# A change to a kernel

A Trainium2 kernel in raw Bass. Each change is traced through the code before it is run; then its result is given, and at the end why.

## The inputs

From the reference program:

~~~python
D_MODEL = 2048
BATCH = 1
SEQ = 256
DEPTH = 1
CHUNK = 64
Q_BLOCK = 128
HEAD_DIM = 128
N_HEADS = 4
BRANCH_W = N_HEADS * HEAD_DIM
N_BRANCH = 3
LEFT_CHUNKS = 8
BAND = (LEFT_CHUNKS + 1) * CHUNK
MAX_REL = 128
N_REL = 2 * MAX_REL + 1
QKVG_COLS = N_BRANCH * 4 * BRANCH_W
IN_COLS = QKVG_COLS + N_HEADS + N_BRANCH * D_MODEL
EPS = 1e-6
NEG = -1e30
CTX_LEN = 256
GRID_W = 64
N_DIR = 2
MIX_WIDTH = D_MODEL
GLA_HEADS = 4
GLA_WIDTH = MIX_WIDTH // 2
GLA_DV = GLA_WIDTH // GLA_HEADS
GLA_DK = GLA_DV // 2
GLA_LR = 16
GLA_NORMALIZER = 16.0
MLSTM_HEADS = 4
MLSTM_WIDTH = MIX_WIDTH - GLA_WIDTH
MLSTM_DV = MLSTM_WIDTH // MLSTM_HEADS
MLSTM_DK = MLSTM_DV // 2
D_FF = 128 * ((8 * D_MODEL // 3 + 127) // 128)
CONV_K = 3
PROJ_SIZES = (GLA_HEADS * GLA_DK, GLA_HEADS * GLA_DK, GLA_WIDTH, GLA_WIDTH, GLA_LR,
              MLSTM_HEADS * MLSTM_DK, MLSTM_HEADS * MLSTM_DK, MLSTM_WIDTH, MLSTM_WIDTH,
              N_DIR * 2 * MLSTM_HEADS)
PROJ_WIDTH = sum(PROJ_SIZES)
def setup_inputs(seed=0):
    out = dict(first_inputs(seed))
    for name, value in second_inputs(seed + 1).items():
        if name != "x":
            out[name + "_2"] = value
    return out
def setup_inputs(seed=0):
    import zlib
    import numpy as np
    out = dict(_drawn_inputs(seed))
    spreads = {}
    factors = {'norm_g': 5.242,
     'b_f': 51.096,
     'b_gate': 8.0,
     'qk_norm_g': 8.0,
     'b_mod_2': 18.256,
     'gla_g_norm_2': 26.152,
     'mlstm_g_norm_2': 200.0,
     'conv_b_2': 64.0,
     'ctx_2': 4.028,
     'c_ctx_2': 3.323,
     'g_norm1_2': 6.475,
     'g_norm2_2': 8.0,
     'gla_w_lr_2': 3.074,
     'gla_b_lr_2': 8.0}
    for name, (base, spread) in spreads.items():
        noise = np.random.default_rng([zlib.crc32(name.encode()), seed]).standard_normal(out[name].shape)
        drawn = base * np.exp(spread * noise) if base else spread * noise
        out[name] = __import__('jax').numpy.asarray(drawn.astype(out[name].dtype))
    for name, factor in factors.items():
        out[name] = (out[name] * factor).astype(out[name].dtype)
    return out
~~~

## The kernel

This version passes the check below. Parts that the changes do not touch are left out, as marked.

~~~python
import concourse.bass as bass
from concourse import mybir
import numpy as np
F32 = mybir.dt.float32
F32R = mybir.dt.float32r
I32 = mybir.dt.int32
ROOT_BITS = 0x5F3759DF
ALU = mybir.AluOpType
ACT = mybir.ActivationFunctionType
AX_X = mybir.AxisListType.X
P = 128
T = 256
RT = T // P
D = 2048
KC = D // P
NBLK = 512
UK = 2
# ... lines 18 to 30 left out
GDV = 256
NORMALIZER = 16.0
DC = D // NBLK
# ... lines 34 to 86 left out
def level_constants():
# ... lines 88 to 90 left out
    for d in range(2):
        for lo, hi in GROUPS:
            for key in range(2):
                for size in LEVEL_SIZES[lo:hi]:
                    half = size // 2
                    mid = col // size * size + half
# ... lines 97 to 101 left out
                    cols = t[(t % size >= half) == (d == key)]
                    sums.append(m[:, cols] / NORMALIZER)
# ... lines 104 to 119 left out
MODC = 6 * D
MOD_BLOCKS = 8
# ... lines 122 to 125 left out
SUM_W = 2 * NBLK
FFN_SUMS = (6, 7)
FFN_FIRST = 3
def row_places():
# ... lines 130 to 134 left out
    for j, u in enumerate(at):
# ... lines 136 to 140 left out
def pair_places():
# ... lines 142 to 149 left out
    for j, unit in enumerate(at):
        sums.setdefault(unit, []).append(j)
        sum_loads.setdefault(at[j - 4] + 4 if j >= 4 else 23 + 3 * j, []).append(j)
    return rows, row_loads, sums, sum_loads
def sum_places():
    first = {2: (8 * B_OUT + 13, 20), 3: (8 * B_CTX + 4, 20), 4: (8 * B_CTX + 27, 20), 5: (8 * B_X + 2, 18)}
    ops, loads = {}, {}
    for n, (start, width) in first.items():
        at = [start + j * width // 16 for j in range(16)]
        for j, u in enumerate(at):
# ... lines 160 to 200 left out
def build(nc, a):
# ... lines 202 to 205 left out
    w_hi = at("w_hi", [P, SLOTS, UK, NBLK], F32R, 16)
    w_lo = at("w_lo", [P, SLOTS, UK, NBLK], F32R, 32)
    a_both = at("a_both", [P, KC, 2, T], F32R, 48)
    a_hi, a_lo = a_both[:, :, 0], a_both[:, :, 1]
# ... lines 210 to 217 left out
    x_sb = at("x_sb", [P, RT, D], F32, 113.5)
    xn = at("xn", [P, RT, D], F32, 113.5)
# ... lines 220 to 256 left out
    ctx_sb = at("ctx_sb", [P, RT, D], F32, 129.5)
# ... lines 258 to 260 left out
    xres = at("xres", [P, RT, D], F32, 161.5)
# ... lines 262 to 283 left out
    gates = at("gates", [P, RT, D], F32, 153.5)
# ... lines 285 to 300 left out
    gtb = at("gtb", [P, D], F32, 129.5)
# ... lines 302 to 311 left out
    x2_sb = at("x2_sb", [P, RT, D], F32, 48)
    squares = at("squares", [P, RT, NBLK], F32, 195.5)
    gt2b = at("gt2b", [P, D], F32, 81)
    gfin = at("gfin", [P, D], F32, 72)
# ... lines 316 to 318 left out
    gemm_ps = nc.alloc_psum_tensor("gemm_ps", [P, 2, RT, NBLK], F32)
# ... lines 320 to 322 left out
    def channel_banks(par):
        return (gemm_ps[:, 0], gemm_ps[:, 1]) if par == 0 else (ps[:, 0:2], ps[:, 2:4])
    x1_d = nc.dram_tensor("x1_d", [T, D], F32, kind="Internal").ap().rearrange("(r p) d -> p r d", p=P)
    x2_d = nc.dram_tensor("x2_d", [T, D], F32, kind="Internal").ap().rearrange("(r p) d -> p r d", p=P)
    fold_d = nc.dram_tensor("fold_d", [P, SUM_W], F32, kind="Internal").ap()
    mod_d = nc.dram_tensor("mod_d", [4, 2, MODC], F32, kind="Internal").ap()
# ... lines 329 to 333 left out
    def S(name):
        if name not in sems:
            sems[name] = nc.alloc_semaphore(name)
        return sems[name]
# ... lines 338 to 349 left out
    hi_done, lo_done, used = S("hi_done"), S("lo_done"), S("used")
    evac_act, evac_dve = S("evac_act"), S("evac_dve")
    w_in = a["w_in"].rearrange("o (j p) c -> p (o j) c", p=P)
    w_up = a["w_up"].rearrange("o n (j p) c -> p (o n j) c", p=P)
    w_out = a["w_out"].rearrange("o (j p) c -> p (o j) c", p=P)
    w_mod = a["w_mod_2"].rearrange("o (j p) c -> p (o j) c", p=P)
    w_in2 = a["w_in_2"].rearrange("o (j p) c -> p (o j) c", p=P)
    w_out2 = a["w_out_2"].rearrange("o (j p) c -> p (o j) c", p=P)
    w_up2 = a["w_up_2"].rearrange("o (j p) (s c) -> p (o j) s c", p=P, s=2)
    w_dn = a["w_down_2"].rearrange("o (j p) c -> p (o j) c", p=P)
    xv = a["x"].rearrange("o (r p) d -> p (o r) d", p=P)
    QKVG_COLS = NBR * 4 * BW
    GATE0 = QKVG_COLS + HEADS
    def turned_value(use, g):
        if use in ("x", "ctx"):
            return whole[:, UK * g:UK * g + UK]
        if use == "x1":
            return whole_x1[UK * g // BU][:, UK * g % BU:UK * g % BU + UK]
        return (tmpM if use == "merged" else tmpT)[:, g % 2]
    def columns(q):
        return T if isinstance(q, int) and U_DOWN // SLOTS - BU // SLOTS <= q < U_DOWN // SLOTS else NBLK
    with nc.Block() as block:
        @block.sync
        def _(sp):
            def unit(q, slot, src):
                if not (isinstance(q, int) and q == 0):
                    sp.wait_ge(lo_done, 4 * q + slot + 1 - SLOTS)
                sp.dma_start(raw[:, slot, 0:src.shape[1], 0:src.shape[2]], src).then_inc(raw_in[slot], 16)
            def row_unit(i):
                n, j = i // BU, i % BU
                if j >= SLOTS or n:
                    sp.wait_ge(sum_used, OPS_AHEAD("rows", n) + 2 * UK * (j - SLOTS + 1))
                row, col = UK * j, n * NBLK
                sp.dma_start(mraw[:, j % SLOTS], w_mod[:, row:row + UK, col:col + NBLK]).then_inc(mod_in[j % SLOTS], 16)
            def sum_unit(n, j):
                if j < SLOTS and n == 0:
                    sp.wait_ge(sum_used, OPS_AHEAD("sum", n) - 2 * UK * (SLOTS - 1 - j))
                elif j < SLOTS and n == FFN_SUMS[0]:
                    sp.wait_ge(used, U_FFN + BU)
                else:
                    sp.wait_ge(sum_used, OPS_AHEAD("sum", n) + j + 1 - SLOTS)
                src = w_mod[:, j, bass.ds(MOD_BLOCKS * NBLK + n * SUM_W, SUM_W)]
                dst = mraw_ffn[:, j % SLOTS] if n in FFN_SUMS else mraw[:, j % SLOTS].rearrange("p k c -> p (k c)")
                sp.dma_start(dst, src).then_inc(mod_in[j % SLOTS], 16)
            def units(w, q, col, first=0, count=BU, row=0, mod=None):
                for i in range(count):
                    s = first + i
                    unit(q + s // SLOTS, s % SLOTS, w[:, row + UK * i:row + UK * i + UK, bass.ds(col, NBLK)])
                    if mod:
                        mod(i)
            def fetches(block):
                def of(i):
                    for unit_of in ROW_LOADS.get((block, i), ()):
                        row_unit(unit_of)
# ... lines 404 to 415 stand in the diff
            sp.dma_start(vrows[52:54, :], a["gla_g_norm_2"].rearrange("o (j p) -> (o j) p", p=P)).then_inc(S("vec_in"), 16)
            sp.dma_start(vrows[54:56, :], a["mlstm_g_norm_2"].rearrange("o (j p) -> (o j) p", p=P)).then_inc(S("vec_in"), 16)
            sp.dma_start(vrows[56:72, :], a["c_2"].rearrange("o (j p) -> (o j) p", p=P)).then_inc(S("vec_in"), 16)
            sp.dma_start(vrows[72:88, :], a["c_ctx_2"].rearrange("(j p) -> j p", p=P)).then_inc(S("vec_in"), 16)
            sp.dma_start(rrows[0:HEADS, 0:2 * MAX_REL + 1], a["rel_bias"].rearrange("o h m -> (o h) m")).then_inc(S("vec_in"), 16)
            sp.dma_start(cst[:, P:], a["const"][:, P:]).then_inc(S("const_in"), 16)
            for i in range(SLOTS, BU):
                unit(i // SLOTS, i % SLOTS, w_in[:, UK * i:UK * i + UK, 0:NBLK])
            sp.dma_start(fl[:, 0, 0:HEADS], a["b_f"][0].partition_broadcast(P)).then_inc(S("wf_in"), 16)
            sp.wait_ge(S("wf_zero"), 1)
            sp.dma_start(wf[:, :, 0:HEADS], w_in[:, :, QKVG_COLS:GATE0]).then_inc(S("wf_in"), 16)
            sp.wait_ge(S("rel_ext"), 1)
            sp.dma_start(ext_d, rel_ext).then_inc(S("rel_out"), 16)
            for i in range(SLOTS):
                row_unit(i)
            units(w_in, 2, NBLK, mod=fetches(1))
            sp.wait_ge(S("rel_out"), 16)
            sp.dma_start(ext_rows_d, ext_d.rearrange("h m -> (h m)").partition_broadcast(P)).then_inc(S("rel_out"), 16)
            for b in range(2, 12):
                units(w_in, 2 * b, b * NBLK, mod=fetches(b))
                if b == 2:
                    sp.wait_ge(S("rel_out"), 32)
                    diagonals = bass.AP(tensor=ext_rows_d.tensor, offset=P - 1, ap=[[HEADS * 384 - 1, P], [384, HEADS], [1, T]])
                    sp.dma_start(relb[:], diagonals).then_inc(S("rel_in"), 16)
            bg = a["b_gate"]
            for g in range(DC):
                if g >= 2:
                    sp.wait_ge(biased, g - 1)
                sp.dma_start(gate_bias[g % 2][:, :], bg[0, g * NBLK:(g + 1) * NBLK].partition_broadcast(P)).then_inc(gbias_in, 16)
                b = 12 + g
                units(w_in, 2 * b, GATE0 + g * NBLK, mod=fetches(b))
            for c in range(DC):
                s = UPU * c
                units(w_up, U_UP0 // SLOTS + s // SLOTS, c * NBLK, s % SLOTS, UPU)
            for c in range(DC):
                for j in range(2):
                    sp.wait_ge(biased, DC + 2 * c + j - 1)
                    sp.dma_start(gate_bias[j][:, :], bg[0, (j + 1) * D + c * NBLK:(j + 1) * D + (c + 1) * NBLK].partition_broadcast(P)).then_inc(gbias_in, 16)
                    q = U_PAIRS // SLOTS + 2 * PAIR // SLOTS * c
                    def row_of_pair(first):
                        def of(i):
                            at_unit = 2 * PAIR * c + PAIR * j + first + i
                            for unit_of in PAIR_ROW_LOADS.get(at_unit, ()):
                                row_unit(unit_of)
                            for row in PAIR_SUM_LOADS.get(at_unit, ()):
                                sum_unit(row // KC, row % KC)
                        return of
                    units(w_in, q, GATE0 + (j + 1) * D + c * NBLK, PAIR * j, mod=row_of_pair(0))
                    units(w_up, q, c * NBLK, PAIR * j + BU, UPU, row=4 * (j + 1), mod=row_of_pair(BU))
            for c in range(DC):
                units(w_out, U_OUT // SLOTS + 2 * c, c * NBLK, mod=fetches(B_OUT + c))
            for i, col in enumerate(CTX_COLS):
                units(w_in2, U_CTX // SLOTS + 2 * i, col, mod=fetches(B_CTX + i))
            for i, col in enumerate(X_COLS):
                units(w_in2, U_X // SLOTS + 2 * i, col, mod=fetches(B_X + i))
            for c in range(DC):
                for i in range(BU):
                    row = UK * ((i + BU // 2) % BU)
                    unit(U_OUT2 // SLOTS + 2 * c + i // SLOTS, i % SLOTS, w_out2[:, row:row + UK, c * NBLK:(c + 1) * NBLK])
            def ffn_units(q, f, n, mod=None):
                for i in range(BU):
                    slot = i % SLOTS
                    sp.wait_ge(lo_done, 4 * q + i + 1 - SLOTS)
# ... lines 479 to 490 left out
            with sp.Fori(0, DC // 2) as i:
                for k in range(2):
                    for u in range(DU):
# ... lines 494 to 496 left out
                        unit(q, s % SLOTS, rows)
            for n in range(4):
                rt, cols = n // 2, slice(n % 2 * D // 2, (n % 2 + 1) * D // 2)
# ... lines 500 to 503 left out
                sp.dma_start(out_v[:, rt, cols], x2_sb[:, rt, cols]).then_inc(S("out_in"), 16)
            sp.wait_ge(S("out_in"), 64)
        @block.gpsimd
        def _(pool):
# ... lines 508 to 527 left out
            def sum_folds(n):
                halves(P, 2)
                cols = mod_d[0, 0:1, MOD_BLOCKS * NBLK + n * SUM_W:MOD_BLOCKS * NBLK + (n + 1) * SUM_W]
                folding(cols, fold_d[0:1], add=False)
                folding(cols, fold_d[1:2])
# ... lines 533 to 535 left out
            def gate_bias(part):
                cols = slice(part * D, (part + 1) * D)
                pool.dma_start(mod_d[0, 0:1, cols], a["b_mod_2"][:, cols], accum_op=ALU.add).then_inc(S("row_bias"), 16)
# ... lines 539 to 547 left out
            pool.dma_start(xres[:], xv).then_inc(S("xres_in"), 16)
            for r in range(2):
                for v in range(2):
                    for g in range(4):
                        at_row = 64 * v + 16 * g
                        pool.dma_start(mvr[at_row:at_row + 16, r], mod_d[g, r, v * D:(v + 1) * D].rearrange("(j p) -> j p", p=P)).then_inc(S("mvr_in"), 16)
            pool.dma_start(mvb[:, :], a["b_mod_2"][0, 0:2 * D].rearrange("(j p) -> j p", p=P)).then_inc(S("mvr_in"), 16)
# ... lines 555 to 583 left out
            pool.dma_start(gtb[:], mod_d[0, 0, 2 * D:3 * D].partition_broadcast(P)).then_inc(S("gt1_in"), 16)
# ... lines 585 to 587 left out
            pool.dma_start(mvr[0:32, 0], mod_d[0, 0, 3 * D:5 * D].rearrange("(j p) -> j p", p=P)).then_inc(S("mvr_in2"), 16)
            pool.dma_start(mvb[:, :], a["b_mod_2"][0, 3 * D:5 * D].rearrange("(j p) -> j p", p=P)).then_inc(S("mvr_in2"), 16)
# ... lines 590 to 602 left out
            pool.dma_start(gt2b[:], mod_d[0, 0, 5 * D:6 * D].partition_broadcast(P)).then_inc(S("gt2_in"), 16)
            for n in range(4):
                pool.wait_ge(used, U_DOWN + 5 + 4 * n)
                rt, cols = n // 2, slice(n % 2 * D // 2, (n % 2 + 1) * D // 2)
                pool.dma_start(x2_sb[:, rt, cols], x2_d[:, rt, cols]).then_inc(S("x2_in"), 16)
            pool.dma_start(gfin[:], a["g_final_2"].partition_broadcast(P)).then_inc(S("x2_in"), 16)
        @block.scalar
        def _(act):
            me = Count(act, S("act_own"))
            def arrived(q, ffn):
                if isinstance(q, int):
                    return 16 * (q + 1 + min(max(q + 1 - U_FFN // SLOTS, 0), (U_DOWN - U_FFN) // SLOTS))
                return 16 * (q + 1 + q + 1 - U_FFN // SLOTS) if ffn else 16 * (q + 1)
            def split(q, slot, ffn=False):
                act.wait_ge(raw_in[slot], arrived(q, ffn))
                if not (isinstance(q, int) and q == 0):
                    act.wait_ge(used, 4 * q + slot + 1 - SLOTS)
                n = columns(q)
                act.activation(w_hi[:, slot, :, 0:n], raw[:, slot, :, 0:n], ACT.Copy).then_inc(hi_done, 1)
            def splits(q, lo, hi, ffn=False):
                for i in range(lo, hi):
                    split(q + i // SLOTS, i % SLOTS, ffn)
            def turned(use, g):
                G = BU * tr_use[use] + g
                act.wait_ge(S("tr_val"), G + 1)
                act.activation(a_hi[:, UK * g:UK * g + UK], turned_value(use, g), ACT.Copy).then_inc(S("tr_hi"), 1)
            def scaled_rows(dst, src, c):
                for rt in range(RT):
                    cols = slice(c * NBLK, (c + 1) * NBLK)
                    ins = act.activation(dst[:, rt, cols], src[:, rt, cols], ACT.Identity, scale=stat[:, 34 + rt:35 + rt])
                ins.then_inc(S("rows_set"), 1)
            def head(hh, i):
                r = hh // HEADS
                if i == 4 and hh > 2 * HEADS:
                    act.wait_ge(S("h_R"), hh - 2 * HEADS)
                    act.activation(probsT[:, :], pC[:, 0:3 * P], ACT.Exp).then_inc(S("h_PTs"), 1)
                if i == 4 and r < NBR:
                    act.wait_ge(S("h_T"), hh + 1)
                    qs = vec[:, 52 + 2 * r:53 + 2 * r] if r < 2 else SCALE
                    ks = vec[:, 53 + 2 * r:54 + 2 * r] if r < 2 else 1.0
                    act.activation(qkgT[:, 0], pA[:, 0:T], ACT.Copy if r == 2 else ACT.Identity, scale=qs)
                    act.activation(qkgT[:, 1], pA[:, T:2 * T], ACT.Copy if r == 2 else ACT.Identity,
                                   scale=ks).then_inc(S("h_qkT"), 1)
                if i == 6 and r < 2:
                    act.wait_ge(S("h_mx"), hh + 1)
                    for rt in range(RT):
                        n = P * (rt + 1)
                        ins = act.activation(probs[:, rt, 0:n], pC[:, rt * T:rt * T + n], ACT.Exp,
                                             bias=stat[:, 16 + rt:17 + rt], accum_out=stat[:, 20 + rt:21 + rt])
                    ins.then_inc(S("h_exp"), 1)
                if i == 6 and r == 2:
                    act.wait_ge(S("h_L"), hh + 1)
                    me(act.activation(zwork[:, 0], pC[:, 0:3 * P], ACT.Abs))
                    me(act.activation(zwork[:, 0], zwork[:, 0], ACT.Exp, scale=-1.0))
                    act.activation(zwork[:, 0], zwork[:, 0], ACT.Ln, bias=1.0).then_inc(S("h_sp"), 1)
                if i == 6 and hh:
                    act.wait_ge(S("h_y"), hh)
                    act.activation(ys_hi[:, hh - 1], yT[:, :], ACT.Copy).then_inc(S("h_yhi"), 1)
# ... lines 661 to 667 stand in the diff
            def turned_tile(rt, g):
                act.wait_ge(S("tr_val"), 2 * rt + g + 1)
                own = slice(rt * P, (rt + 1) * P)
                act.activation(a_hi[:, 4 * g:4 * g + 4, own], whole[:, 4 * g:4 * g + 4, own], ACT.Copy).then_inc(S("tr_hi"), 1)
            splits(0, 0, 1)
            turned_tile(0, 0)
            splits(0, 1, 2)
            turned_tile(0, 1)
            splits(0, 2, 4)
            turned_tile(1, 0)
            turned_tile(1, 1)
            def condition():
                act.wait_ge(S("cs_zero"), 1)
                for r in range(2):
                    ins = act.activation(cs[:, :, r], pC[:, 56 + 16 * r:72 + 16 * r], ACT.Silu)
                ins.then_inc(S("cs_set"), 1)
            def forget_gates(B, i):
                if (B, i) == (3, 8):
                    act.wait_ge(S("f_cneg"), 1)
                    act.wait_ge(S("const_in"), 16)
                    act.activation(ident_r[:, :], ident, ACT.Copy)
                    act.activation(masks_r[:, :], C("m_causal", n=3 * P), ACT.Copy)
                    act.activation(sel_r[:, :], C("sel"), ACT.Copy).then_inc(S("rounded"), 1)
                if (B, i) == (2, 6):
                    act.wait_ge(S("f_val"), 1)
                    me(act.activation(fl[:, 3:5, 0:HEADS], fl[:, 1:3, 0:HEADS], ACT.Abs))
                    me(act.activation(fl[:, 3:5, 0:HEADS], fl[:, 3:5, 0:HEADS], ACT.Exp, scale=-1.0))
                    act.activation(fl[:, 3:5, 0:HEADS], fl[:, 3:5, 0:HEADS], ACT.Ln, bias=1.0).then_inc(S("f_sp"), 1)
            def head_squares(seg, t, rt):
                act.wait_ge(evac_act, 4 * seg + t + 1)
                for h in range(HEADS):
                    col = head_col(t, rt, h)
                    lo = t * BW + h * HD
                    ins = act.activation(squared[:, :], br[seg % 2][:, rt, lo:lo + HD], ACT.Square,
                                         accum_out=head_stat[:, 0, col:col + 1])
                    if (t, rt, h) == (1, RT - 1, HEADS - 1):
                        ins.then_inc(S("head_ss"), 1)
                    else:
                        me(ins)
            def evict(seg, b):
                B = 4 * seg + b
                if seg == 3:
                    act.wait_ge(biased, b + 1)
                    act.activation(xn[:, :, b * NBLK:(b + 1) * NBLK], gemm_ps[:, B % 2], ACT.Sigmoid).then_inc(evac_act, 1)
                    return
                act.wait_ge(used, BU * (B + 1))
                if B == 0:
                    act.wait_ge(S("n_root"), 1)
                for rt in range(RT):
                    ins = act.activation(br[seg % 2][:, rt, b * NBLK:(b + 1) * NBLK], gemm_ps[:, B % 2, rt],
                                         ACT.Silu if b == 3 else ACT.Identity, scale=stat[:, 34 + rt:35 + rt])
# ... lines 719 to 747 left out
            with act.Fori(0, DC) as c:
                q = U_PAIRS // SLOTS + 2 * PAIR // SLOTS * c
                for j in range(2):
# ... lines 751 to 753 left out
                    act.activation(sg[:], gemm_ps[:, 0] if j else ps[:, 0:2], ACT.Sigmoid).then_inc(evac_act, 1)
# ... lines 755 to 789 left out
            for cb in range(6):
# ... lines 791 to 803 left out
                act.activation(dst[:, :, cb % 3 * NBLK:(cb % 3 + 1) * NBLK], gemm_ps[:, (B_CTX + cb) % 2], ACT.Copy).then_inc(evac_act, 1)
            pre = sx[:, 0:2].rearrange("p a b -> p (a b)").rearrange("p (t d g h) -> p t d g h", t=4, d=2, g=2)
            sp8 = sx[:, 2].rearrange("p (t d h) -> p t d h", t=4, d=2)
            def step(s):
# ... lines 808 to 831 left out
                if s in (25, 26, 29, 30):
                    half = (s - 25) % 4
                    act.activation(spd[half][:], spd[half][:], ACT.Ln, bias=1.0).then_inc(S("g_sp"), 1)
# ... lines 835 to 926 left out
            for xb in range(12):
# ... lines 928 to 939 left out
                act.activation(dst, gemm_ps[:, (B_X + xb) % 2],
# ... lines 941 to 951 left out
            def scaled_tile(rt, c):
                cols = slice(c * NBLK, (c + 1) * NBLK)
                ins = act.activation(y[:, rt, cols], xres[:, rt, cols], ACT.Identity, scale=stat[:, 34 + rt:35 + rt])
# ... lines 955 to 1013 left out
            for rt in range(RT):
                last_square(rt, x2_sb, lambda rt: squares[:, rt], 2)
                act.wait_ge(S("root_out"), RT + rt + 1)
                act.activation(x2_sb[:, rt, 0:D // 2], x2_sb[:, rt, 0:D // 2], ACT.Identity,
                               scale=stat[:, 34 + rt:35 + rt]).then_inc(S("out_left"), 1)
        @block.vector
        def _(dve):
            me = Count(dve, S("dve_own"))
            def split(q, slot):
                dve.wait_ge(hi_done, 4 * q + slot + 1)
                n = columns(q)
                dve.tensor_tensor(w_lo[:, slot, :, 0:n], raw[:, slot, :, 0:n], w_hi[:, slot, :, 0:n].bitcast(F32),
                                  ALU.subtract).then_inc(lo_done, 1)
# ... lines 1027 to 1039 left out
            def turned(use, g, scale=None, bias=None):
                G = BU * tr_use[use] + g
                dve.wait_ge(S("tr_ps"), G + 1)
                if g >= 2 and use in ("merged", "y", "x2"):
                    dve.wait_ge(S("tr_hi"), G - 1)
# ... lines 1045 to 1055 left out
            def turned_rest(use, g):
                dve.wait_ge(S("tr_hi"), BU * tr_use[use] + g + 1)
                dve.tensor_tensor(a_lo[:, UK * g:UK * g + UK], turned_value(use, g),
                                  a_hi[:, UK * g:UK * g + UK].bitcast(F32), ALU.subtract).then_inc(S("tr_lo"), 1)
            def roots():
                inverse_root(stat[:, 32:34], stat[:, 34:36], D, stat[:, 36:38], stat[:, 38:40])
# ... lines 1062 to 1065 left out
            def last_block(rt, dst, bank, gate, tmp):
                cols = slice((DC - 1) * NBLK, D)
                me(dve.tensor_tensor(tmp[:, rt], gemm_ps[:, bank, rt], gate[:, cols], ALU.mult))
                ins = dve.tensor_tensor(dst[:, rt, cols], dst[:, rt, cols], tmp[:, rt], ALU.add)
                ins.then_inc(evac_dve if rt else S("tile_in"), 1)
            def tile_root(rt, nth):
# ... lines 1072 to 1074 left out
                me(dve.tensor_scalar(t, u, 1.0 / D, EPS, ALU.mult, ALU.add))
# ... lines 1076 to 1081 left out
            def first_roots():
                inverse_root(stat[:, 32:34], stat[:, 34:36], D, stat[:, 36:38], stat[:, 38:40])
# ... lines 1084 to 1098 left out
            def head(hh, i):
# ... lines 1100 to 1107 left out
                if i == 6 and r < 2:
                    dve.wait_ge(S("h_L"), hh + 1)
                    for rt in range(RT):
                        part = pC[:, rt * T:rt * T + P * (rt + 1)]
# ... lines 1112 to 1115 left out
                        ins = dve.tensor_tensor_reduce(out=part, in0=part, in1=bias, scale=1.0, scalar=-3e38,
# ... lines 1117 to 1189 left out
            def small_vectors(part):
                if part == 0:
# ... lines 1192 to 1195 left out
                if part == 1:
# ... lines 1197 to 1199 left out
                if part == 2:
# ... lines 1201 to 1247 left out
            def turned_tile_rest(rt, g):
                dve.wait_ge(S("tr_hi"), 2 * rt + g + 1)
                chunks, own = slice(4 * g, 4 * g + 4), slice(rt * P, (rt + 1) * P)
                dve.tensor_tensor(a_lo[:, chunks, own], whole[:, chunks, own], a_hi[:, chunks, own].bitcast(F32),
                                  ALU.subtract).then_inc(S("tr_lo"), 1)
# ... lines 1253 to 1265 left out
            for seg in range(4):
                for b in range(4):
                    B = 4 * seg + b
                    for i in range(4 if B == 0 else 2, 10):
                        if seg == 3 and b and i == 3:
                            with_bias(b - 1, gemm_ps[:, (B - 1) % 2], BU * B)
# ... lines 1272 to 1290 left out
            with_bias(3, gemm_ps[:, (B_UP0 - 1) % 2], U_UP0)
            for c in range(DC):
# ... lines 1293 to 1296 left out
                cols = slice(c * NBLK, (c + 1) * NBLK)
                dve.tensor_tensor(merged[:, :, cols], gemm_ps[:, (B_UP0 + c) % 2], xn[:, :, cols], ALU.mult).then_inc(evac_dve, 1)
# ... lines 1299 to 1306 left out
            def gated_part(p):
                dve.wait_ge(evac_act, 16 + p + 1)
                dve.wait_ge(used, U_PAIRS + PAIR * (p + 1))
                for rt in range(RT):
                    ins = dve.tensor_tensor(sg[:, rt], gemm_ps[:, 1, rt], sg[:, rt], ALU.mult)
# ... lines 1312 to 1316 left out
            for p in range(2 * DC):
                for i in range(2, PAIR + 2):
# ... lines 1319 to 1323 left out
                    if i == BU + 2:
                        with_bias(DC + p, gemm_ps[:, 0] if p % 2 else ps[:, 0:2], U_PAIRS + PAIR * p + BU)
# ... lines 1326 to 1331 left out
            def mod_vectors(bank, cols, g, bias, parts=4):
                both = vec[:, cols:cols + 32]
# ... lines 1334 to 1340 left out
                s = vec[:, cols + 16:cols + 32]
# ... lines 1342 to 1352 left out
            for c in range(DC):
# ... lines 1354 to 1374 left out
                dve.tensor_tensor(xs, gemm_ps[:, c % 2], xs, ALU.add).then_inc(evac_dve, 1)
# ... lines 1376 to 1407 left out
            def step(s):
                if s == 2:
                    dve.wait_ge(S("tr_lo"), TR("x1"))
# ... lines 1411 to 1466 left out
                if s in (26, 27, 30, 31):
                    pair, half = (s - 26) // 4, (s - 26) % 4
                    t = 2 * pair + half
                    dve.wait_ge(S("g_la"), (1, 2, 4, 6)[t])
                    dve.wait_ge(S("g_sp"), 3 * pair + half + 2)
                    dve.tensor_tensor(decays(t), decays(t), spd[half][:], ALU.subtract).then_inc(S("g_la"), 1)
# ... lines 1473 to 1494 left out
                if 34 <= s < 62:
# ... lines 1496 to 1499 left out
                    if i in (4, 6):
# ... lines 1501 to 1505 left out
                        for n, (t, lo, hi) in enumerate(tiles[d]):
# ... lines 1507 to 1510 left out
                    if i in (5, 7):
# ... lines 1512 to 1514 left out
                        for n, (t, lo, hi) in enumerate(tiles[d]):
# ... lines 1516 to 1532 left out
                    if i == 8:
# ... lines 1534 to 1540 left out
                        for d in range(2):
                            for rt in range(RT):
                                dst = y[:, rt, D // 2 + h * GDV:D // 2 + (h + 1) * GDV]
# ... lines 1544 to 1563 left out
                if s == 72:
                    dve.wait_ge(S("y_ss_m"), HEADS)
                    head_norms(slice(HEADS, 2 * HEADS))
# ... lines 1567 to 1570 left out
                if s == 91:
                    dve.wait_ge(S("y_ss"), HEADS - 1)
                    head_norms(slice(0, HEADS - 1))
                if s == 96:
                    dve.wait_ge(S("y_ss"), HEADS)
                    head_norms(slice(HEADS - 1, HEADS))
# ... lines 1577 to 1583 left out
            def gated(g):
                cols = slice(g * GDV, (g + 1) * GDV)
                for rt in range(RT):
                    ins = dve.scalar_tensor_tensor(out=y[:, rt, cols], in0=y[:, rt, cols], scalar=sx[:, 9, 8 * rt + g:8 * rt + g + 1],
                                                   in1=gates[:, rt, cols], op0=ALU.mult, op1=ALU.mult)
                ins.then_inc(S("y_ready"), 1)
            tiles = (((0, 0, T), (1, 0, T), (2, 0, T), (3, P, T)), ((0, 0, T), (1, 0, T), (3, 0, T), (2, 0, P)))
            def decays_lo(h):
                dve.wait_ge(S("la_split"), 2 * h + 1)
                own = slice(h * HD, (h + 1) * HD)
                dve.tensor_tensor(la_lo[:, :, :, own], la[:, :, :, own], la_hi[h % 2][:].bitcast(F32), ALU.subtract).then_inc(S("la_split"), 1)
            def gla_mult(k):
# ... lines 1596 to 1599 left out
                kk = lambda rt: gqT[:, h % 2, 1, rt * P:(rt + 1) * P]
                if v in LEVEL_FILLS:
# ... lines 1602 to 1606 left out
                    for l in range(*GROUPS[g]):
# ... lines 1608 to 1611 left out
                        ins = dve.tensor_tensor(by_half(lk[:, l])[:, ::-1], e(1), by_half(kk(rt))[:, ::-1], ALU.mult)
                    ins.then_inc(S("g_mult"), 1)
                if v == 4:
                    dve.wait_ge(S("g_free"), TURNS(k))
                    for n in range(2):
                        dve.tensor_tensor(edge[:, 4 * n], edge[:, 4 * n], kk(n), ALU.mult)
# ... lines 1618 to 1624 left out
            def gla_mask(k):
# ... lines 1626 to 1632 left out
                halves = slice(0, HALF), slice(HALF, P)
# ... lines 1634 to 1656 left out
            for c in range(DC):
# ... lines 1658 to 1689 left out
                cols = slice(c * NBLK, (c + 1) * NBLK)
                for rt in range(RT):
                    ins = dve.tensor_tensor(sg[:, rt], gemm_ps[:, c % 2, rt], gtb[:, cols], ALU.mult)
                me(ins)
                dve.tensor_tensor(xres[:, :, cols], xres[:, :, cols], sg[:], ALU.add).then_inc(evac_dve, 1)
# ... lines 1695 to 1748 left out
            for c in range(DC):
                if c:
                    splits(U_DOWN // SLOTS, DU * c + 2, DU * c + 10)
                    done = slice((c - 1) * NBLK, c * NBLK)
# ... lines 1753 to 1762 left out
                cols = slice(c * NBLK, (c + 1) * NBLK)
                for rt in range(RT):
                    ins = dve.tensor_tensor(tmp_dn[:, rt], gemm_ps[:, c % 2, rt], gt2b[:, cols], ALU.mult)
                me(ins)
                dve.tensor_tensor(x2_sb[:, :, cols], x2_sb[:, :, cols], tmp_dn[:], ALU.add).then_inc(evac_dve, 1)
            def scaled_right(rt):
                third, last = slice(2 * NBLK, 3 * NBLK), slice(3 * NBLK, D)
# ... lines 1770 to 1785 left out
        def _(pe):
            def product(u0, slot0, bank, hi, lo, units, chunk0=0, after=None, chunks=None, n=NBLK,
# ... lines 1788 to 1794 left out
                out = gemm_ps[:, bank] if out is None else out
                def part_of_unit(i, kk, rt):
                    k, slot = UK * i + kk, (slot0 + i) % SLOTS
                    for part, (x, w) in enumerate(((hi, w_hi), (hi, w_lo), (lo, w_hi))):
                        mm = pe.matmul(out[:, rt, 0:n], x[:, chunk0 + k, rt * P:(rt + 1) * P], w[:, slot, kk, 0:n],
                                       start=(k == 0 and part == 0),
                                       stop=(k == chunks - 1 and part == 2))
                    return mm
                for i in range(units):
                    if turned:
                        pe.wait_ge(S("tr_lo"), BU * tr_use[turned] + i + 1)
                    kks = [kk for kk in range(UK) if UK * i + kk < chunks]
                    if i == units - by_tile:
                        for j in range(i, units):
                            pe.wait_ge(lo_done, u0 + j + 1)
                            for kk in range(UK):
                                if UK * j + kk < chunks:
                                    mm = part_of_unit(j, kk, 0)
                        mm.then_inc(S("tile_ps"), 1)
                    pe.wait_ge(lo_done, u0 + i + 1)
                    for kk in kks:
                        for rt in range(RT) if i < units - by_tile else (RT - 1,):
                            mm = part_of_unit(i, kk, rt)
# ... lines 1818 to 1825 left out
            def turn(use, src, first, g):
# ... lines 1827 to 1837 left out
                for k in range(UK):
                    for rt in range(RT):
# ... lines 1840 to 1842 left out
                        part = src[:, rt, from_col:from_col + P]
                        mm = pe.transpose(out, part, ident)
# ... lines 1845 to 1892 left out
                        mm = pe.matmul(out, qT[:, rt * P:(rt + 1) * P], kT[:, 0:n], start=True, stop=True)
                else:
                    pe.matmul(pC[:, 0:T], kT[:, 0:P], qT[:, 0:T], start=True, stop=False, skip_group_check=True)
                    mm = pe.matmul(pC[:, T:3 * P], kT[:, P:T], qT[:, P:T], start=False, stop=False, skip_group_check=True)
                mm.then_inc(S("h_L"), 1)
            def probabilities(hh):
                pe.wait_ge(S("h_p"), hh + 1)
                if hh < 2 * HEADS:
                    for n, (rt, kt) in enumerate(((0, 0), (1, 0), (1, 1))):
                        mm = pe.transpose(pC[:, n * P:(n + 1) * P], probs[:, rt, kt * P:(kt + 1) * P], ident)
                    mm.then_inc(S("h_PT"), 1)
                else:
                    lk = zwork[:, 1]
                    kw = dict(start=False, skip_group_check=True)
                    pe.matmul(pC[:, 0:T], C("neg_suf_in"), lk[:, 0:T], stop=False, **kw)
                    pe.matmul(pC[:, P:T], C("neg_all"), lk[:, T:3 * P], stop=False, **kw)
                    pe.matmul(pC[:, T:3 * P], C("neg_suf_in"), lk[:, T:3 * P], stop=False, **kw)
                    pe.matmul(pC[:, 0:P], ident_r[:, :], masks_r[:, 2 * P:], stop=False, **kw)
                    pe.matmul(pC[:, T:3 * P], ident_r[:, :], masks_r[:, 2 * P:], stop=True, **kw).then_inc(S("h_R"), 1)
            def outputs(hh):
                r, h = hh // HEADS, hh % HEADS
                pe.wait_ge(S("h_PTs"), hh + 1)
                if hh:
                    pe.wait_ge(S("h_y"), hh)
                v = br[r % 2][:, :, 2 * BW + h * HD:2 * BW + (h + 1) * HD]
                pe.matmul(pB[:, T:2 * T], v[:, 0], probsT[:, 0:T], start=True, stop=False)
                pe.matmul(pB[:, T + P:2 * T], v[:, 1], probsT[:, T:3 * P], start=False, stop=True).then_inc(S("h_O"), 1)
            def forget_gates(B, u):
                if (B, u) == (0, 7):
                    pe.wait_ge(S("const_in"), 16)
                    pe.wait_ge(S("cs_set"), 1)
                if (B, u) == (1, 7):
                    pe.wait_ge(S("wf_in"), 32)
                    narrow_product(wf, "x").then_inc(S("f_parts"), 1)
                if (B, u) == (2, 1):
                    pe.wait_ge(S("f_copied"), 1)
                    stacked(fparts).then_inc(S("f_ps"), 1)
                if (B, u) == (3, 1):
                    pe.wait_ge(S("f_log"), 1)
                    lf = [log_forget[:, rt] for rt in range(RT)]
                    crow = pC[:, 0:T]
                    pe.matmul(crow[:, 0:P], lf[0], C("neg_pre_in"), start=True, stop=True)
                    pe.matmul(crow[:, P:T], lf[0], C("neg_all"), start=True, stop=False)
                    mm = pe.matmul(crow[:, P:T], lf[1], C("neg_pre_in"), start=False, stop=True)
                    mm.then_inc(S("f_c"), 1)
            pe.wait_ge(S("ident_in"), 32)
            pe.transpose(pC[:, 96:112], gain0[:, :], ident[0:16, 0:16]).then_inc(S("n_vecT"), 1)
            def turn_tile(rt, g):
                if rt:
                    pe.wait_ge(S("tr_val"), 2 * rt + g - 1)
                for k in range(4):
# ... lines 1944 to 1949 stand in the diff
                    for kk in range(UK):
                        k = UK * i + kk
                        for rt in tiles:
                            for part, (x, w) in enumerate(((a_hi, w_hi), (a_hi, w_lo), (a_lo, w_hi))):
                                mm = pe.matmul(gemm_ps[:, 0, rt], x[:, k, rt * P:(rt + 1) * P], w[:, i % SLOTS, kk],
                                               start=(k == 0 and part == 0), stop=(k == KC - 1 and part == 2))
                    return mm
                pe.wait_ge(S("x_in0"), 16)
# ... lines 1958 to 1970 stand in the diff
                    if i == 1:
                        pe.wait_ge(S("vec_in"), 144)
                        pe.transpose(pC[:, 0:88], vrows[0:88, :], ident[0:88, 0:88]).then_inc(S("n_vecT"), 1)
                    if i in (1, 3):
                        turn("x", x_sb, 0, 5 + i // 2)
                for i in range(SLOTS, BU):
                    unit(i, (0, 1), i + 1).then_inc(used, 1)
                    if i == SLOTS:
                        turn("x", x_sb, 0, 7)
                    forget_gates(0, i)
            first_block()
            for seg in range(4):
                for b in range(4):
                    B = 4 * seg + b
                    if B >= 2:
                        pe.wait_ge(evac_act, B - 1)
                    def after(u):
                        if seg:
                            head(HEADS * (seg - 1) + b, u)
                        else:
                            forget_gates(B, u)
                    if B:
                        product(BU * B, 0, B % 2, a_hi, a_lo, BU, after=after)
            pe.wait_ge(S("h_ylo"), HEADS)
            for c in range(DC):
                B = B_UP0 + c
                if c < 2:
                    pe.wait_ge(evac_act, B - 1)
                else:
                    pe.wait_ge(evac_dve, c - 1)
                product(U_UP0 + UPU * c, UPU * c, B % 2, ys_hi, ys_lo, UPU, after=lambda u: head(NBR * HEADS, UPU * c + u))
            pe.wait_ge(evac_dve, DC - 1)
            pe.wait_ge(S("h_ylo"), NBR * HEADS)
            for n in range(DC // 2):
                for c2 in range(2):
                    c = 2 * n + c2
                    for j in range(2):
                        u0 = U_PAIRS + 2 * PAIR * c + PAIR * j
                        pe.wait_ge(evac_act, 16 + max(2 * c + j - 1, 0))
                        product(u0, PAIR * j, 0, a_hi, a_lo, BU, out=gemm_ps[:, 0] if j else ps[:, 0:2])
                        pe.wait_ge(evac_dve, DC + 2 * c + j)
                        if (c, j) == (DC - 1, 1):
                            pe.wait_ge(evac_act, 16 + 2 * c + j)
                        product(u0 + BU, PAIR * j + BU, 1, ys_hi, ys_lo, UPU, chunk0=4 * (j + 1),
                                turning_next=("merged", merged, 0) if (c, j) == (DC - 1, 1) else None)
            for c in range(DC):
                if c:
                    pe.wait_ge(evac_dve, 12 + c - 1)
                else:
                    pe.wait_ge(evac_act, 16 + 2 * DC)
                def after(u):
# ... lines 2022 to 2026 left out
                product(U_OUT + BU * c, 0, c % 2, a_hi, a_lo, BU, turning=("merged", merged, 0) if c == 0 else None,
# ... lines 2028 to 2037 left out
            for cb in range(6):
# ... lines 2039 to 2047 left out
                product(U_CTX + BU * cb, 0, (B_CTX + cb) % 2, a_hi, a_lo, BU, after=after,
# ... lines 2049 to 2051 left out
            def step(s):
# ... lines 2053 to 2056 left out
                if s == 13:
                    pe.wait_ge(S("m_lf"), 1)
                    F = pC[:, P:P + 32].rearrange("p (t d h) -> p t d h", t=4, d=2)
                    for t, d, terms in ((0, 0, (("suf_ex", 0), ("all", 1))), (1, 0, (("suf_ex", 1),)),
# ... lines 2061 to 2063 left out
                        for n, (name, t2) in enumerate(terms):
# ... lines 2065 to 2091 left out
                if 28 <= s < 32:
# ... lines 2093 to 2100 left out
                    for n, (name, t2) in enumerate(terms):
# ... lines 2102 to 2146 left out
            def num(h, d):
                v = [cm[:, 0, BW:], cm[:, 1, BW:], xm[:, 0, 2 * BW:], xm[:, 1, 2 * BW:]]
                for rt in range(RT):
                    seen = [(t, 2 * P * n + rt * P - lo) for n, (t, lo, hi) in enumerate(tiles[d]) if lo <= rt * P < hi]
                    for n, (t, at0) in enumerate(seen):
# ... lines 2152 to 2199 left out
            def gla_score(k):
# ... lines 2201 to 2207 left out
                for l in range(4 * g, 4 * g + 4):
# ... lines 2209 to 2212 left out
                    for b in range(2):
                        own = slice(b * HALF, (b + 1) * HALF)
                        other = slice((1 - b) * HALF, (2 - b) * HALF) if l == 0 else own
# ... lines 2216 to 2238 left out
            for xb in range(12):
# ... lines 2240 to 2242 left out
                product(U_X + BU * xb, 0, (B_X + xb) % 2, a_hi, a_lo, BU, after=after,
# ... lines 2244 to 2257 left out
            for c in range(DC):
# ... lines 2259 to 2264 left out
                product(U_OUT2 + BU * c, 0, c % 2, a_hi, a_lo, BU, after=after,
                        turning=("y", y, KC // 2) if c == 0 else None, ahead=Y_AHEAD, by_tile=SLOTS if c == DC - 1 else 0)
            def ffn_block(b, par, nf=2):
# ... lines 2268 to 2276 left out
                for i in range(BU):
                    if isinstance(b, int) and b == 0:
                        pe.wait_ge(S("tr_lo"), BU * tr_use["x2"] + i + 1)
                    pe.wait_ge(lo_done, U_FFN + BU * b + i + 1)
                    tiles = [(banks[:, f], (side * nf + f) * P) for side, banks in enumerate(channel_banks(par)) for f in range(nf)]
                    for kk in range(UK):
                        k = UK * i + kk
                        for bank, c0 in tiles:
                            pe.matmul(bank.rearrange("p (a t) -> p a t", a=2), w_hi[:, i % SLOTS, kk, c0:c0 + P],
                                      a_both[:, k], start=(k == 0), stop=False)
                    for kk in range(UK):
                        k = UK * i + kk
                        for bank, c0 in tiles:
                            mm = pe.matmul(bank[:, 0:T], w_lo[:, i % SLOTS, kk, c0:c0 + P], a_hi[:, k],
# ... lines 2291 to 2317 left out
_OUTS = [((1, T, D), "float32")]
def kernel(**inputs):
# ... lines 2320 to 2331 left out
    for i, (shape, dtype) in enumerate(_OUTS):
# ... lines 2333 to 2338 left out
~~~

## The check

Each version is built for the chip and then run in the instruction-level simulator with its race detector on. The run must end, and the outputs must be finite and agree with the reference within bounds. A version can fail by a data race, a semaphore race, a deadlock, NaN or inf, wrong values, a read of memory that it has not written, or a refusal by the build. The simulator fills memory that was never written with NaN and refuses most reads of bytes that still belong to an earlier tile.

## Change 1, to the kernel above

~~~diff
--- before.py
+++ after.py
@@ -404,12 +404,17 @@
                     for row in SUM_LOADS.get((block, i), ()):
                         sum_unit(row // 16, row % 16)
                 return of
+            def x_piece(rt, half):
+                cols = slice(half * D // 2, (half + 1) * D // 2)
+                sp.dma_start(x_sb[:, rt, cols], xv[:, rt, cols]).then_inc(S(f"x_in{rt}"), 16)
+            x_piece(0, 0)
             sp.dma_start(cst[:, 0:P], a["const"][:, 0:P]).then_inc(S("ident_in"), 16)
             sp.dma_start(gain0[:, :], a["norm_g"].rearrange("o (j p) -> (o j) p", p=P)).then_inc(S("ident_in"), 16)
-            sp.dma_start(x_sb[:, 0], xv[:, 0]).then_inc(S("x_in0"), 16)
             units(w_in, 0, 0, count=2)
-            sp.dma_start(x_sb[:, 1], xv[:, 1]).then_inc(S("x_in1"), 16)
+            x_piece(1, 0)
             units(w_in, 0, 0, first=2, count=SLOTS - 2, row=2 * UK)
+            x_piece(0, 1)
+            x_piece(1, 1)
             for i, name in enumerate(("norm_g", "g_norm1_2", "g_norm2_2")):
                 sp.dma_start(vrows[16 * i:16 * i + 16, :], a[name].rearrange("o (j p) -> (o j) p", p=P)).then_inc(S("vec_in"), 16)
             sp.dma_start(vrows[48:52, :], a["qk_norm_g"].rearrange("o g p -> (o g) p")).then_inc(S("vec_in"), 16)
@@ -661,7 +666,7 @@
             act.wait_ge(S("eps_set"), 1)
             me(act.activation(stat[:, 41:42], gbias[:, 0:1], ACT.Square))
             def row_squares(rt):
-                act.wait_ge(S(f"x_in{rt}"), 16)
+                act.wait_ge(S(f"x_in{rt}"), 32)
                 act.activation(br[0][:, rt], x_sb[:, rt], ACT.Square, accum_out=stat[:, 32 + rt:33 + rt])
                 if rt == RT - 1:
                     act.activation(stat[:, 40:41], gbias[:, 0:1], ACT.Copy).then_inc(S("n_ss"), 1)
@@ -1944,6 +1949,16 @@
                     mm = pe.transpose(ps[:, g, k * P:(k + 1) * P], x_sb[:, rt, (4 * g + k) * P:(4 * g + k + 1) * P], ident)
                 mm.then_inc(S("tr_ps"), 1)
             def first_block():
+                def first_unit():
+                    pe.wait_ge(S("tr_hi"), 1)
+                    pe.wait_ge(hi_done, 1)
+                    for part, (x, w) in enumerate(((a_hi, w_hi), (a_hi, w_lo), (a_lo, w_hi))):
+                        if part == 1:
+                            pe.wait_ge(lo_done, 1)
+                        if part == 2:
+                            pe.wait_ge(S("tr_lo"), 1)
+                        for kk in range(UK):
+                            pe.matmul(gemm_ps[:, 0, 0], x[:, kk, 0:P], w[:, 0, kk], start=(part == 0 and kk == 0), stop=False)
                 def unit(i, tiles, turned):
                     pe.wait_ge(S("tr_lo"), turned)
                     pe.wait_ge(lo_done, i + 1)
@@ -1958,13 +1973,18 @@
                 for g in range(2):
                     turn_tile(0, g)
                 for i in range(SLOTS):
-                    unit(i, (0,), i // 2 + 1)
+                    if i == 0:
+                        first_unit()
+                    else:
+                        unit(i, (0,), i // 2 + 1)
                     if i == 0:
                         pe.wait_ge(S("x_in1"), 16)
                         turn_tile(1, 0)
                     if i == 1:
                         turn_tile(1, 1)
                     if i == 3:
+                        for rt in range(RT):
+                            pe.wait_ge(S(f"x_in{rt}"), 32)
                         turn("x", x_sb, 0, 4)
                 for i in range(SLOTS):
                     unit(i, (1,), 2 + i // 2 + 1).then_inc(used, 1)
~~~

### Trace

1. The hunks in order.
 - SP: `x_piece(rt, half)` replaces two whole-row-tile loads with four DMAs of [128, 1024] fp32. Each adds 16 to `x_in{rt}`. The order is (0,0), two `ident_in` DMAs, weight units 0 and 1, (1,0), units 2 to SLOTS-1, (0,1), (1,1).
 - ScalarE: `row_squares` waits for 32 on `x_in{rt}` in place of 16.
 - TensorE: a new `first_unit` covers unit 0, row tile 0, into `gemm_ps[:, 0, 0]`. It waits on `tr_hi`, `hi_done`, `lo_done` and `tr_lo`.
 - TensorE: the slot loop calls `first_unit` at i = 0, and waits for 32 on both `x_in` semaphores before `turn("x", x_sb, 0, 4)` at i = 3.

2. Do the four pieces cover x_sb? `cols = slice(half * D // 2, (half + 1) * D // 2)` gives 0:1024 for half 0 and 1024:2048 for half 1. Source and destination carry the same slices, 128 partitions by 4 KiB, inside the tile. All of x_sb is written, and no address changes.

3. Which columns does each early reader need? `turn_tile(rt, g)` reads `x_sb[:, rt, (4 * g + k) * P:(4 * g + k + 1) * P]`. For g = 0 that is columns 0 to 511, and for g = 1 it is 512 to 1023. Both lie in half 0. `turn("x", x_sb, 0, 4)` handles chunks 8 and 9, columns 1024 to 1279, so it needs half 1 of both row tiles. The new loop of `wait_ge(..., 32)` precedes it. The calls with g = 5, 6 and 7 come later on the same engine. Column coverage is right wherever the wait really names the intended piece.

4. ScalarE's squares read `x_sb[:, rt]` whole, all 2048 columns. Two pieces give 32, and `act.wait_ge(S(f"x_in{rt}"), 32)` asks for both. At 32 nothing else can have contributed, so this read is covered.

5. Can the greater wait hang? Before `x_piece(1, 1)` SP issues only the constants and units with q = 0. `unit` skips its wait for them: `if not (isinstance(q, int) and q == 0)`. SP therefore issues all four pieces without waiting on any engine, and both counts reach 32. No cycle arises.

6. `first_unit` arithmetic. Part 0 multiplies a_hi by w_hi for kk = 0 and 1, part 1 a_hi by w_lo, part 2 a_lo by w_hi. Only part 0, kk 0 has `start=True`. That matmul clears the bits of the bank and overwrites all 512 columns; the other five add. The old order within unit 0 was kk outside part; the same six products are summed in another order. Unit 1 begins at k = 2, so it does not start again, and `stop` still falls at k = 15 in a later unit.

7. `first_unit` waits. `tr_hi` at 1 is the first `turned_tile(0, 0)`, which writes a_hi chunks 0 to 3, row tile 0; the matmuls read chunks 0 and 1, columns 0:P. `hi_done` at 1 is slot 0 of w_hi, split just before by `splits(0, 0, 1)`. `lo_done` at 1 is slot 0 of w_lo. `tr_lo` at 1 is `turned_tile_rest(0, 0)`, as its wait `2 * rt + g + 1` on `tr_hi` shows. Each semaphore's first increment comes from one engine in queue order, so each of these waits names one producer. The row tile 1 pass still calls `unit(0, (1,), ...)`, and the slot cannot be refilled before its `used` increment. This part closes.

8. Now the first x wait: `pe.wait_ge(S("x_in0"), 16)`, followed by `turn_tile(0, 0)`. Formerly one DMA of 16 fed x_in0, so 16 meant that it had all landed. Now `x_piece(0, 0)` and `x_piece(0, 1)` both feed it, up to 32. Does anything make SP hold piece (0,1) until (0,0) has landed? Between them stand two `ident_in` DMAs, the units of slots 0 to SLOTS-1 and `x_piece(1, 0)`, none preceded by a wait, as step 5 found. Both pieces can be in flight together.

9. Does the queue order close that? The Trainium skill's DMA page says that completion is not FIFO per issuing engine and that two in-flight DMAs on one semaphore can pass a wait early: each engine posts its own +1. Here, for example, fifteen engines may have finished (0,0) while one that has not finished is made up for by an increment of the later piece on another engine. Then x_in0 reads 16 while some partitions of columns 0 to 1023 are not yet written. Issue order gives likelihood, not an order.

10. Does another wait before `turn_tile(0, 0)` stand in for it? `pe.wait_ge(S("ident_in"), 32)` names the identity and gain0, other DMAs that SP issues after (0,0). The lines between the x_in0 wait and `for g in range(2)` that are printed add nothing.

11. The same on x_in1: `pe.wait_ge(S("x_in1"), 16)` precedes `turn_tile(1, 0)`, and both (1,0) and (1,1) feed it. The distance in the queue is shorter, only the units from slot 2 and piece (0,1). This is a second occurrence.

12. Is shared counting used elsewhere in the kernel in a way that would excuse this? `ident_in` is waited for at 32 and `vec_in` at 144, their full totals; `rel_out` is waited for at 16 before SP issues its second increment; `raw_in[slot]` is reused only after `lo_done`. `gbias_in` may have two loads in flight, but the line that waits on it is left out, so it decides nothing.

13. Weighing. The new product, the column split and the 32 waits hold. The likely fault is the pair of waits for 16 on x_in0 and x_in1, each on a semaphore that two unordered DMAs feed. The x_in0 wait comes first. The forecast is a semaphore race at the x_in0 wait. The remaining doubt is whether the detector counts DMAs of one queue as ordered.

Verdict before the run: it fails with a semaphore race (chance of passing: 35 in 100).

### Result

The version failed with a semaphore race.

~~~text
SemaphoreRace: PE (I-10023) waits for semaphore $120 x_in1 >= 16, which can be met by SP (I-170) (incremented it to 16) and also by SP (I-174) (incremented it to 32): on hardware the wait may pass after either.
~~~

## Trying a fix

Step 11 found this wait: PE's x_in1 >= 16 can be met by SP I-170, `x_piece(1, 0)`, or I-174, `x_piece(1, 1)`, whose counts the message gives as 16 and 32. Step 8's x_in0 is fed by two DMAs in the same way. Each half needs its own semaphore.

~~~diff
--- before.py
+++ after.py
@@ -407,5 +407,5 @@
             def x_piece(rt, half):
                 cols = slice(half * D // 2, (half + 1) * D // 2)
-                sp.dma_start(x_sb[:, rt, cols], xv[:, rt, cols]).then_inc(S(f"x_in{rt}"), 16)
+                sp.dma_start(x_sb[:, rt, cols], xv[:, rt, cols]).then_inc(S(f"x_right{rt}" if half else f"x_in{rt}"), 16)
             x_piece(0, 0)
             sp.dma_start(cst[:, 0:P], a["const"][:, 0:P]).then_inc(S("ident_in"), 16)
@@ -667,5 +667,6 @@
             me(act.activation(stat[:, 41:42], gbias[:, 0:1], ACT.Square))
             def row_squares(rt):
-                act.wait_ge(S(f"x_in{rt}"), 32)
+                act.wait_ge(S(f"x_in{rt}"), 16)
+                act.wait_ge(S(f"x_right{rt}"), 16)
                 act.activation(br[0][:, rt], x_sb[:, rt], ACT.Square, accum_out=stat[:, 32 + rt:33 + rt])
                 if rt == RT - 1:
@@ -1985,5 +1986,5 @@
                     if i == 3:
                         for rt in range(RT):
-                            pe.wait_ge(S(f"x_in{rt}"), 32)
+                            pe.wait_ge(S(f"x_right{rt}"), 16)
                         turn("x", x_sb, 0, 4)
                 for i in range(SLOTS):
~~~

Each of the four x semaphores now has one DMA and a full count of 16, so no wait on them has a second producer. ScalarE waits for both halves; TensorE has already waited for the left halves when it reaches the right ones. All four DMAs are still issued without a wait. Two more semaphores must fit, and a left-out reader or a race behind `first_unit` could still show, though its printed waits each name one producer. Chance of passing: 87 in 100.

The patched version passed the check.

The run confirms that the kernel passes with each half on its own semaphore; the patched version was not run on a chip. It does not prove the `x_in0` half of the hunk, which no run tested alone. The patch cures the fault. It keeps the split, the four DMAs without a wait between them and `first_unit`, and spends two more semaphores, `x_right0` and `x_right1`.

## Why change 1 failed

The deciding rule is about order. Where no other wait stands in for it, an increment of a DMA that a wait for at least a count did not count is safe only when it is ordered after the wait or after the increments that it counted. The right half's was ordered after neither. In the original kernel one DMA per semaphore protected the same wait.

A chip could be harmed too: by the Trainium skill's DMA page, stale partitions were observed on trn2 under such sharing. Stale x would then be transposed; not run.

The trace in hindsight. Steps 8 and 9 gave the mechanism, and step 11 placed the fault at the wait that the message names. The forecast in step 13 named the `x_in0` wait, and the report named `x_in1`. The `x_in0` wait has the same form, but it follows the wait for 32 on `ident_in`, whose DMAs SP issues after `x_piece(0, 0)`.

The patched version does not have the ambiguous wait. The failing result settles step 13's doubt: the detector does not treat these two SP DMAs as ordered. Step 3's columns for `turn` rest partly on its left-out body, and step 12 left `gbias_in` open.

To carry over. When one DMA load is split into pieces that increment the same semaphore, check each wait below the new total: if a later piece's increment is ordered neither after that wait nor after the increments that the wait counts, and no other wait stands in for the first piece, the wait no longer names the first piece, even on one issuing queue.
